# A change to a kernel

A Trainium2 kernel in Tile for eight cores. Each change is traced through the code before it is run; then its result is given, and at the end why.

## The inputs

From the reference program:

~~~python
D_MODEL = 1024
BATCH = 1
SEQ = 1024
DEPTH = 2
MIX_WIDTH = D_MODEL
ATT_WIDTH = MIX_WIDTH // 2
FOURIER_WIDTH = MIX_WIDTH - ATT_WIDTH
N_HEADS = 8
HEAD_DIM = ATT_WIDTH // (2 * N_HEADS)
V_HEAD_DIM = 2 * HEAD_DIM
N_FGROUPS = 4
FGROUP_DIM = FOURIER_WIDTH // N_FGROUPS
IN_COLS = 3 * ATT_WIDTH + FOURIER_WIDTH
D_FF = ((8 * D_MODEL + 3 * 256 - 1) // (3 * 256)) * 256
Q_BLOCK = 128
LN_EPS = 1e-5
SUBLN_EPS = 1e-5
ALPHA = (2.0 * DEPTH) ** 0.25
BETA = (8.0 * DEPTH) ** -0.25
LAMBDA_STD = 0.1
kernel_name = 'hymba_diffattn_fnet_deepnorm_encoder'
_drawn_inputs = setup_float32
def setup_float32(seed: int = 0) -> dict:
    key = jax.random.key(0)
    ks = jax.random.split(key, 16)
    f32 = jnp.float32
    nrm = lambda k, shape: jax.random.normal(k, shape, f32)
    return {
        'x': nrm(ks[0], (BATCH, SEQ, D_MODEL)),
        'ln_in_g': 1.0 + 0.01 * nrm(ks[1], (D_MODEL,)),
        'ln_in_b': 0.01 * nrm(ks[2], (D_MODEL,)),
        'w_in': nrm(ks[3], (DEPTH, D_MODEL, IN_COLS)) * D_MODEL ** -0.5,
        'lam_params': LAMBDA_STD * nrm(ks[4], (DEPTH, 4, HEAD_DIM)),
        'subln_g': 1.0 + 0.01 * nrm(ks[5], (DEPTH, V_HEAD_DIM)),
        'w_f': nrm(ks[6], (DEPTH, N_FGROUPS, FGROUP_DIM, FGROUP_DIM)) * FGROUP_DIM ** -0.5,
        'b_f': 0.01 * nrm(ks[7], (DEPTH, FOURIER_WIDTH)),
        'w_o': nrm(ks[8], (DEPTH, MIX_WIDTH, D_MODEL)) * (MIX_WIDTH ** -0.5 * BETA),
        'ln1_g': 1.0 + 0.01 * nrm(ks[9], (DEPTH, D_MODEL)),
        'ln1_b': 0.01 * nrm(ks[10], (DEPTH, D_MODEL)),
        'w_gu': nrm(ks[11], (DEPTH, D_MODEL, 2 * D_FF)) * D_MODEL ** -0.5,
        'w_down': nrm(ks[12], (DEPTH, D_FF, D_MODEL)) * (D_FF ** -0.5 * BETA),
        'ln2_g': 1.0 + 0.01 * nrm(ks[13], (DEPTH, D_MODEL)),
        'ln2_b': 0.01 * nrm(ks[14], (DEPTH, D_MODEL)),
    }
def setup_float32(seed=0):
    import zlib
    import numpy as np
    out = dict(_drawn_inputs(seed))
    spreads = {}
    factors = {'ln_in_g': 4.741,
     'ln_in_b': 2.824,
     'lam_params': 4.736,
     'subln_g': 35.763,
     'b_f': 33.919,
     'ln1_g': 3.685,
     'ln1_b': 3.479,
     'ln2_g': 3.815,
     'ln2_b': 3.603}
    for name, (base, spread) in spreads.items():
        noise = np.random.default_rng([zlib.crc32(name.encode()), seed]).standard_normal(out[name].shape)
        drawn = base * np.exp(spread * noise) if base else spread * noise
        out[name] = __import__('jax').numpy.asarray(drawn.astype(out[name].dtype))
    for name, factor in factors.items():
        out[name] = (out[name] * factor).astype(out[name].dtype)
    return out
def setup_inputs():
    return {k: jnp.asarray(v).astype(jnp.bfloat16) for k, v in setup_float32(0).items()}
~~~

## The kernel

This version passes the check below.

~~~python
import math
import numpy as np
import concourse.bass as bass
from concourse import mybir
from concourse.libnrt import CoreAddress, get_dma_mask_from_physical
from concourse.replica_groups import logical_to_physical_core_id
BF = mybir.dt.bfloat16
H = mybir.dt.float16
F = mybir.dt.float32
FR = mybir.dt.float32r
AF = mybir.ActivationFunctionType
OP = mybir.AluOpType
AX = mybir.AxisListType
GROUPS = [list(range(8))]
ALPHA = (2.0 * 2) ** 0.25
EPS = 1e-5
NB = 12
def input_shard_spec():
    eight = ("core_a", "core_b", "hbm")
    return {
        "x": (None, eight, None),
        "w_f": (None, ("core_a", "core_b"), None, "hbm"),
        "b_f": (None, eight),
    }
def _tables():
    n = np.arange(1024)
    tt = np.arange(512).reshape(256, 2).T.reshape(512)
    ang = 2 * np.pi * ((np.outer(n[:512], tt)) % 1024) / 1024
    cs = np.stack([np.cos(ang) / 32, np.sin(ang) / 32])
    cs = cs.reshape(2, 4, 128, 512).transpose(2, 0, 1, 3).reshape(128, 2 * 4 * 512)
    m = np.arange(128)
    ang = 2 * np.pi * ((np.outer(m, m)) % 128) / 128
    cc = np.stack([np.cos(ang), np.sin(ang)]).transpose(1, 0, 2).reshape(128, 256) / math.sqrt(128)
    alt = np.where(n % 2 == 0, 1.0, -1.0).reshape(8, 128).T / 32
    ident = np.eye(128)
    small = np.concatenate([cc, ident, alt], 1).astype(np.float16)
    slopes = 2.0 ** -np.arange(1, 9)
    aug = np.zeros((8, 3, 3, 1024), np.float32)
    for c in range(8):
        s = slopes[c]
        aug[c, 1:, 0] = 1
        aug[c, 0, 1] = s * n
        aug[c, 0, 2] = 1
        aug[c, 1, 1] = -1
        aug[c, 1, 2] = s * n
        aug[c, 2, 1] = 1
        aug[c, 2, 2] = -s * n
    d = -2.0 * np.maximum(m[None, :] - m[:, None], 0)
    diag = np.stack([s * d for s in slopes]).astype(np.float16)
    return cs.astype(np.float16), small, aug, diag, ident.astype(np.float32)
def kernel(tc, ins, outs):
    nc = tc.nc
    V, S, G, T = nc.vector, nc.scalar, nc.gpsimd, nc.tensor
    cs_np, small_np, aug_np, diag_np, ident_np = _tables()
    cs_d = nc.inline_tensor(cs_np, name="cs_tab")
    small_d = nc.inline_tensor(small_np, name="small_tab")
    aug_d = nc.inline_tensor(aug_np, name="aug_tab")
    diag_d = nc.inline_tensor(diag_np, name="diag_tab")
    ident_d = nc.inline_tensor(ident_np, name="ident_tab")
    pid = nc.sync.partition_id()
    from contextlib import ExitStack, contextmanager
    with ExitStack() as es:
        cp = es.enter_context(tc.sbuf_pool(name="const", bufs=1))
        wp = es.enter_context(tc.sbuf_pool(name="wring", bufs=NB))
        ap = es.enter_context(tc.sbuf_pool(name="acts", bufs=1))
        tp = es.enter_context(tc.sbuf_pool(name="tmp", bufs=3))
        pp = es.enter_context(tc.psum_pool(name="psc", bufs=1))
        cur = [None]
        def bank(pool, tag, bufs, dt=F, cols=512):
            return pool.tile([128, cols], dt, tag=tag, bufs=bufs, name="ps" + tag)
        def bA():
            return bank(cur[0], "A", 3)
        def bB():
            return bank(cur[0], "B", 3)
        def bS():
            return bank(cur[0], "S", 3, F, 1024)
        def bC():
            return bank(pp, "C", 2)
        def bCh():
            return bank(pp, "C", 2, H, 1024)
        def phase(name):
            @contextmanager
            def f():
                with tc.psum_pool(name=name, bufs=1) as p:
                    cur[0] = p
                    yield
                cur[0] = None
            return f()
        pieces = {}
        gate = [None]
        def gated(d):
            if gate[0] is not None:
                tc.add_manual_dep(d.ins, gate[0].ins.name, mybir.DependencyInfo(mybir.DependencyClass.Sync, mybir.DependencyReason.DATA), reason="gate")
            return d
        def dma(out, in_):
            return gated(nc.sync.dma_start(out=out, in_=in_))
        def wtile(key):
            t = wp.tile([128, 4096], BF, tag="w", name="w")
            pieces[key] = t
            return t
        def load_in(l, half, q):
            w = ins["w_in"][l].rearrange("(k p) n -> p k n", p=128)
            t = wtile((l, half, q))
            if half == "qk":
                dma(out=t[:].rearrange("p (k n) -> p k n", k=4), in_=w[:, 4 * q:4 * q + 4, 0:1024])
            else:
                dma(out=t[:].rearrange("p (k n) -> p k n", k=8), in_=w[:, :, 1024 + 512 * q:1536 + 512 * q])
        def load_o(l):
            wa = ins["w_o"][l, 0:512].rearrange("(r p) n -> p r n", p=64)
            wf = ins["w_o"][l, 512:1024].rearrange("(r p) n -> p r n", p=64)
            for q in range(2):
                t = wtile((l, "o", q))
                tv = t[:].rearrange("p (k n) -> p k n", k=4)
                dma(out=tv[0:64], in_=wa[:, 4 * q:4 * q + 4, :])
                dma(out=tv[64:128], in_=wf[:, 4 * q:4 * q + 4, :])
        def load_ffn(l, k0, k1):
            seq = []
            wg = ins["w_gu"][l].rearrange("(k p) n -> p k n", p=128)
            wd = ins["w_down"][l].rearrange("(k p) n -> p k n", p=128)
            def gu(j):
                t = wtile((l, "gu", j))
                tv = t[:].rearrange("p (k n) -> p k n", k=8)
                dma(out=tv[:, :, 0:256], in_=wg[:, :, 256 * j:256 * j + 256])
                dma(out=tv[:, :, 256:512], in_=wg[:, :, 2816 + 256 * j:2816 + 256 * j + 256])
            def dn(i):
                t = wtile((l, "dn", i))
                n = min(4, 22 - 4 * i)
                dma(out=t[:, 0:n * 1024].rearrange("p (k n) -> p k n", k=n), in_=wd[:, 4 * i:4 * i + n, :])
            for i in range(6):
                seq += [(gu, j) for j in (2 * i, 2 * i + 1) if j < 11] + [(dn, i)]
            for f, i in seq[k0:k1]:
                f(i)
        bc = {}
        bcsrc = {"in_g": ins["ln_in_g"][:], "in_b": ins["ln_in_b"][:]}
        for l in range(2):
            for n in ("ln1_g", "ln1_b", "ln2_g", "ln2_b"):
                bcsrc[f"{n}{l}"] = ins[n][l]
        def load_bc(*keys):
            for key in keys:
                t = ap.tile([128, 1024], BF, tag="bc", bufs=4, name="bc")
                dma(out=t[:], in_=bcsrc[key].unsqueeze(0).to_broadcast([128, 1024]))
                bc[key] = t
        xt = cp.tile([128, 1024], BF, name="xt")
        nc.sync.dma_start(out=xt[:], in_=ins["x"][0])
        wz = cp.tile([128, 512], BF, name="wz")
        V.memset(wz[:], 0.0)
        az = cp.tile([128, 1], F, name="az")
        S.activation(az[:], wz[:, 0:1], AF.Copy)
        load_bc("in_g", "in_b")
        identR = cp.tile([128, 128], FR, name="identR")
        ident32 = identR[:].bitcast(F)
        small = cp.tile([128, 392], H, name="small")
        nc.sync.dma_start(out=small[:], in_=small_d[:, :])
        load_in(0, "qk", 0)
        load_in(0, "qk", 1)
        QK3 = cp.tile([128, 3, 1024], FR, name="QK3")
        Q, KL, KR = QK3[:, 0, :], QK3[:, 1, :], QK3[:, 2, :]
        for eng, b, k in ((G, 32, slice(0, 3)), (V, 96, slice(0, 2)), (G, 96, slice(2, 3))):
            eng.memset(QK3[b:b + 32, k].bitcast(F), 0.0)
        for b in (32, 96):
            nc.sync.dma_start(out=QK3[b:b + 3].bitcast(F), in_=aug_d[bass.ds(pid, 1)].rearrange("o i r n -> (o r) i n"))
        D = cp.tile([128, 128], H, name="D")
        nc.sync.dma_start(out=D[:], in_=diag_d[bass.ds(pid, 1)].rearrange("o r n -> (o r) n"))
        lamt = cp.tile([128, 256], BF, name="lamt")
        nc.sync.dma_start(out=lamt[:], in_=ins["lam_params"].rearrange("l a d -> (l a d)").unsqueeze(0).to_broadcast([128, 256]))
        wf_sb = cp.tile([128, 2, 64], BF, name="wf_sb")
        nc.sync.dma_start(out=wf_sb[:], in_=ins["w_f"].rearrange("l o c d -> c (l o) d"))
        nc.sync.dma_start(out=ident32, in_=ident_d[:, :])
        load_in(0, "vu", 0)
        prow = cp.tile([32, 128], BF, name="prow")
        G.memset(prow[:], 0.0)
        nc.sync.dma_start(out=prow[0:2, 0:64], in_=ins["subln_g"][:, :])
        nc.sync.dma_start(out=prow[0:2, 64:128], in_=ins["b_f"][:, :])
        nc.sync.dma_start(out=prow[2:4, 0:64], in_=ins["b_f"][:, :])
        CS = cp.tile([128, 2, 4, 512], H, name="CS")
        ident16 = small[:, 256:384]
        cch = small[:, 0:256].rearrange("p (a c) -> p a c", a=2)
        alt = small[:, 384:392]
        nhalf = cp.tile([128, 8], F, name="nhalf")
        G.memset(nhalf[:], -0.5)
        v1 = cp.tile([128, 8, 66], H, name="v1")
        G.memset(v1[:, :, 64:66], 1.0)
        v_sb = v1[:, :, 0:64]
        nmpad = []
        for i in range(2):
            t = cp.tile([128, 128], BF, name=f"nmpad{i}")
            G.memset(t[:], 0.0)
            nmpad.append(t)
        u_sb = cp.tile([128, 8, 128], H, name="u_sb")
        mixR = cp.tile([128, 8, 128], H, name="mixR")
        qsc = cp.tile([128, 1], F, name="qsc")
        V.memset(qsc[0:64, :], 32.0 ** -0.5)
        V.memset(qsc[64:128, :], 1.0)
        HALF = (slice(0, 512), slice(512, 1024))
        def halves(key):
            return [bc[key][:, h] for h in HALF]
        def warm(ps, n, lhsT, rhs):
            for _ in range(n):
                T.matmul(ps, lhsT=lhsT, rhs=rhs, start=True, stop=True)
        def ln_begin(zp, g, eps=EPS):
            st = tp.tile([128, 3, 6], F, name="st")
            for i, (c, n, z) in enumerate(zp):
                V.bn_stats(out=st[:, i, :], in_=z)
            mv = tp.tile([128, 2], F, name="mv")
            V.bn_aggr(out=mv[:], in_=st[:, 0:len(zp), :])
            ve = tp.tile([128, 1], F, name="ve")
            V.tensor_scalar(out=ve[:], in0=mv[:, 1:2], scalar1=eps, scalar2=None, op0=OP.add)
            rs = tp.tile([128, 1], F, name="rs")
            G.tensor_tensor(out=rs[:], in0=ve[:], in1=nhalf[:, 0:1], op=OP.pow)
            A = ap.tile([128, 1024], F, name="A")
            def centre(i):
                for c, n, z in zp:
                    if c // 512 == i:
                        V.scalar_tensor_tensor(out=A[:, c:c + n], in0=z, scalar=mv[:, 0:1], in1=g[i][:, c - 512 * i:c - 512 * i + n], op0=OP.subtract, op1=OP.mult)
            def scaled_half():
                nb = tp.tile([128, 1], F, name="nb")
                V.scalar_tensor_tensor(out=nb[:], in0=mv[:, 0:1], scalar=-1.0, in1=rs[:], op0=OP.mult, op1=OP.mult)
                xh = ap.tile([128, 512], H, name="xh")
                for c, n, z in zp:
                    if c >= 512:
                        S.activation(xh[:, c - 512:c - 512 + n], z, AF.Identity, scale=rs[:], bias=nb[:])
                return xh
            return A, rs, centre, scaled_half
        def ln_end(out, ln, b, i, first=True):
            A, rs, centre, _ = ln
            if first:
                centre(i)
            V.scalar_tensor_tensor(out=out[:, HALF[i]], in0=A[:, HALF[i]], scalar=rs[:], in1=b[i], op0=OP.mult, op1=OP.add)
        def to_inproj(zh, g, b, eps=EPS):
            ln = ln_begin(zh, g, eps)
            hres = ap.tile([128, 1024], H, tag="hres", bufs=1, name="hres")
            hi = ap.tile([128, 8, 128], H, name="hi")
            for i in range(2):
                ln_end(hres, ln, b, i)
                ps = bCh()
                for k in range(4):
                    kt = 4 * i + k
                    T.transpose(ps[:, 128 * k:128 * k + 128], hres[:, 128 * kt:128 * kt + 128], ident16)
                S.activation(hi[:, 4 * i:4 * i + 4, :].rearrange("p k r -> p (k r)"), ps[:, 0:512], AF.Copy)
            return hi, hres
        def inproj(l, hi, first, mid):
            qk = ap.tile([128, 8, 128], FR, name="qk")
            banks = [bS(), bS()]
            for half in range(2):
                w = pieces[(l, "qk", half)][:].rearrange("p (k n) -> p k n", k=4)
                for s in range(8):
                    p = banks[s // 4]
                    o = 128 * (s % 4)
                    for k in range(4):
                        for side in range(2):
                            T.matmul(
                                p[64 * side:64 * side + 64, o:o + 128],
                                lhsT=w[:, k, 512 * side + 64 * s:512 * side + 64 * s + 64],
                                rhs=hi[:, 4 * half + k, :],
                                start=(half == 0 and s % 4 == 0 and k == 0),
                                stop=(half == 1 and s % 4 == 3 and k == 3),
                                skip_group_check=True,
                            )
            evac = S.activation(qk[:, 0:4, :].rearrange("p s r -> p (s r)"), banks[0][:, 0:512], AF.Copy, scale=qsc[:])
            V.tensor_scalar(out=qk[:, 4:8, :].rearrange("p s r -> p (s r)"), in0=banks[1][:, 0:512], scalar1=qsc[:], scalar2=None, op0=OP.mult)
            pat = "R p S f -> S p R f"
            v3 = lambda t, b: t[b:b + 32, :].rearrange("p (r f) -> p r f", r=8)
            with tc.collective(replica_groups=GROUPS, shared_outs=[v1[:], QK3[:]], sems=3) as cc:
                n = [0, 0]
                for m, dst, p0 in ((0, Q, 0), (0, KL, 64), (1, KR, 64)):
                    for c in range(2):
                        n[m] += cc.remote_dma_broadcast_einops(v3(dst, 64 * c), qk[p0 + 32 * c:p0 + 32 * c + 32], remote_sem=cc.sems[m], rearrange=pat)
                if l == 0:
                    gate[0] = cc.last_trigger
                    load_in(0, "vu", 1)
                    gate[0] = None
                first()
                pv = bS()[:, 0:512]
                if l == 0:
                    warm(pv, 7, wz[:, 0:128], wz[:])
                w = pieces[(l, "vu", 0)][:].rearrange("p (k n) -> p k n", k=8)
                for kt in range(8):
                    T.matmul(pv, lhsT=hi[:, kt, :], rhs=w[:, kt, :], start=kt == 0, stop=kt == 7)
                vs = ap.tile([128, 8, 64], H, name="vs")
                S.activation(vs[:], pv.rearrange("p (s d) -> p s d", s=8), AF.Copy)
                mid()
                cc.wait_inc(cc.sems[0], n[0], acquire=[QK3[:, 0:2]])
                m = cc.remote_dma_broadcast_einops(v_sb, vs[:], remote_sem=cc.sems[2], rearrange=pat)
                gate[0] = cc.last_trigger
                load_o(l)
                if l == 0:
                    for a in range(2):
                        dma(out=CS[:, a].rearrange("p k n -> p (k n)"), in_=cs_d[:, 2048 * a:2048 * a + 2048])
                else:
                    load_bc("ln1_g1", "ln1_b1", "ln2_g1", "ln2_b1")
                gate[0] = None
                cc.wait_inc(cc.sems[1], n[1], acquire=[QK3[:, 2:3]])
                cc.wait_inc(cc.sems[2], m, acquire=[v1[:]])
        def uproj(l, hi, part, st):
            pu = st["pu"]
            w = pieces[(l, "vu", 1)][:].rearrange("p (k n) -> p k n", k=8)
            for kt in (2 * part, 2 * part + 1):
                T.matmul(pu, lhsT=hi[:, kt, :], rhs=w[:, kt, :], start=kt == 0, stop=kt == 7)
            if part < 3:
                return
            us = ap.tile([128, 8, 128], H, name="us")
            usv = us[:].rearrange("p (g h) c -> p g h c", h=2)
            S.activation(usv[:, :, 0, :], pu.rearrange("p (g c) -> p g c", g=4), AF.Copy)
            G.tensor_copy(usv[:, :, 1, :], usv[:, :, 0, :])
            with tc.collective(replica_groups=GROUPS, shared_outs=[u_sb[:]], sems=1) as cc:
                n = cc.remote_dma_broadcast_einops(u_sb[:], us[:], remote_sem=cc.sems[0], rearrange="R p S f -> S p R f")
                gate[0] = cc.last_trigger
                cc.wait_inc(cc.sems[0], n, acquire=[u_sb[:]])
            if l == 0:
                load_bc("ln1_g0", "ln1_b0", "ln2_g0", "ln2_b0")
            load_ffn(l, 0, 4 if l == 0 else 5)
            gate[0] = None
        def fourier_weights(l):
            ab = ap.tile([128, 2, 128], H, tag="ab", bufs=2, name="ab")
            ps = bC()
            for i in range(2):
                T.matmul(ps[:, 64 * i:64 * i + 64], lhsT=cch[:, i, :], rhs=wf_sb[:, l, :], start=True, stop=True)
            for i in range(2):
                V.tensor_scalar(out=ab[:, 0, 64 * i:64 * i + 64], in0=ps[:, 0:64], scalar1=1.0 / ALPHA, scalar2=None, op0=OP.mult)
                V.tensor_scalar(out=ab[:, 1, 64 * i:64 * i + 64], in0=ps[:, 64:128], scalar1=(2.0 * i - 1) / ALPHA, scalar2=None, op0=OP.mult)
            return ab
        def attention(l, ab, mixT, hi, hres):
            hi4 = hi[:, 0:4, :].rearrange("p k r -> p (k r)")
            st = {}
            def fourier_f():
                uf = ap.tile([128, 2, 4, 128], H, name="uf")
                G.tensor_tensor(out=uf[:, 0], in0=u_sb[:, 0:4, :], in1=u_sb[:, 4:8, :], op=OP.add)
                G.tensor_tensor(out=uf[:, 1], in0=u_sb[:, 0:4, :], in1=u_sb[:, 4:8, :], op=OP.subtract)
                st["uf"] = uf
            def fourier_g(a):
                uf = st["uf"]
                if a == 0:
                    st["g"] = ap.tile([128, 1025], H, name="g")
                g = st["g"]
                pg = bC()
                if a:
                    p6 = bS()
                    for kt in range(4):
                        T.matmul(p6[:, 0:1], lhsT=uf[:, 0, kt, :], rhs=alt[:, kt:kt + 1], start=kt == 0, stop=kt == 3)
                for e in range(2):
                    o = slice(256 * e, 256 * e + 256)
                    for kt in range(4):
                        T.matmul(pg[:, o], lhsT=uf[:, e, kt, :], rhs=CS[:, a, kt, o], start=kt == 0 and e == 0, stop=kt == 3 and e == 1, skip_group_check=True)
                if a:
                    S.activation(g[:, 512:1024], pg[:], AF.Copy)
                    S.activation(g[:, 1024:1025], p6[:, 0:1], AF.Copy)
                else:
                    V.tensor_copy(g[:, 0:512], pg[:])
            def fourier_y():
                g = st["g"]
                b0, b1 = pT[0:64, 2 + l:3 + l], pT[64:128, l:l + 1]
                m = mixT[64:128].rearrange("p s r -> p (s r)")
                py = bS()
                ev, od, p6 = py[:, 0:256], py[:, 512:768], py[:, 768:769]
                for p, e in ((ev, 0), (od, 1)):
                    for a in range(2):
                        T.matmul(p, lhsT=ab[:, a, :], rhs=g[:, 512 * a + 256 * e:512 * a + 256 * e + 256], start=a == 0, stop=a == 1, skip_group_check=True)
                T.matmul(p6, lhsT=ab[:, 0, :], rhs=g[:, 1024:1025], start=True, stop=True, skip_group_check=True)
                for e, p in ((0, ev), (1, od)):
                    S.activation(m[:, e:512:2], p[0:64], AF.Identity, bias=b0)
                    S.activation(m[:, 1022 + e:512:-2], p[64:128, 1 - e:256], AF.Identity, bias=b1)
                S.activation(m[:, 512:513], p6[64:128], AF.Identity, bias=b1)
            def nat(t, h):
                if h == 0:
                    st["nm", t] = tp.tile([128, 2, 2], BF, name="nm")
                ps = bS()
                q = slice(128 * t, 128 * t + 128)
                lo_, hi_, mid = 512 * h, 512 * h + 512, 128 * t + 128
                diag = t // 4 == h
                for c in range(2):
                    if diag:
                        o = 512 * c + 128 * (t % 4)
                        T.matmul(ps[:, o:o + 128], lhsT=ident16, rhs=D[:], start=True, stop=False, skip_group_check=True)
                seg = []
                if mid > lo_:
                    seg.append((KL, lo_, min(hi_, mid)))
                if mid < hi_:
                    seg.append((KR, max(lo_, mid), hi_))
                for i, (kk, a, b) in enumerate(seg):
                    for c in range(2):
                        r = slice(64 * c, 64 * c + 64)
                        T.matmul(ps[:, 512 * c + a - lo_:512 * c + b - lo_], lhsT=Q[r, q], rhs=kk[r, a:b], start=i == 0 and not diag, stop=i == len(seg) - 1, skip_group_check=True)
                st["n", t, h] = ps
            def rowmax(t, h):
                nm = st["nm", t]
                V.tensor_reduce(out=nm[:, h, :], in_=st["n", t, h][:].rearrange("p (c k) -> p c k", c=2), axis=AX.X, op=OP.max, negate=True)
                if h == 1:
                    V.tensor_tensor(out=nmpad[t % 2][:, 32:128:64], in0=nm[:, 0, :], in1=nm[:, 1, :], op=OP.min)
            def copymax(t, h):
                if h == 0:
                    st["cb", t] = ap.tile([128, 2, 1024], BF, name="cb")
                S.activation(st["cb", t][:, :, 512 * h:512 * h + 512], st["n", t, h][:].rearrange("p (c k) -> p c k", c=2), AF.Copy)
            def copymax2(t):
                junk = ap.tile([128, 1024], BF, name="cbj")
                for c in range(2):
                    V.tensor_scalar(out=junk[:], in0=st["cb", t][:, c, :], scalar1=-1.0, scalar2=3e38, op0=OP.mult, op1=OP.min, accum_out=nmpad[t % 2][:, 32 + 64 * c:33 + 64 * c])
            def qaug(blk):
                W = 128 * len(blk)
                q0 = 128 * blk[-1]
                ps = bC()
                T.matmul(ps[:, 0:W], lhsT=identR[:], rhs=Q[:, q0:q0 + W], start=True, stop=False, skip_group_check=True)
                for t in blk:
                    o = 128 * t - q0
                    T.matmul(ps[:, o:o + 128], lhsT=nmpad[t % 2][:], rhs=ident16, start=False, stop=t == blk[-1], skip_group_check=True)
                qa = tp.tile([128, 256], FR, tag="qa", bufs=2, name="qa")
                S.activation(qa[:, 0:W], ps[:, 0:W], AF.Copy)
                P = ap.tile([128, 4096], H, tag="P", bufs=2, name="P")
                J = 512 // W
                P = P[:, 0:16 * W].rearrange("p (u c j q) -> p u c j q", c=2, j=J, q=W)
                for t in blk:
                    st["blk", t] = qa, P, J, 128 * t - q0
                st["qa", blk] = qa, P, J, q0, W
            def expT(blk, u):
                qa, P, J, q0, W = st["qa", blk]
                ps = bS()
                first = [True, True]
                def mm(c, out, **kw):
                    T.matmul(out, start=first[c], skip_group_check=True, **kw)
                    first[c] = False
                for j in range(J):
                    kt = J * u + j
                    if kt in blk:
                        for c in range(2):
                            o = 512 * c + W * j + 128 * kt - q0
                            mm(c, ps[:, o:o + 128], lhsT=D[:], rhs=ident16, stop=False)
                for j in range(J):
                    kt = J * u + j
                    nr = min(max(128 * kt - q0, 0), W)
                    for kk, a, b in ((KR, 0, nr), (KL, nr, W)):
                        for c in range(2):
                            if a < b:
                                r = slice(64 * c, 64 * c + 64)
                                o = 512 * c + W * j
                                mm(c, ps[:, o + a:o + b], lhsT=kk[r, 128 * kt:128 * kt + 128], rhs=qa[r, a:b], stop=j == J - 1 and b == W)
                S.activation(P[:, u].rearrange("p c j q -> p (c j q)"), ps[:], AF.Exp)
            def pv(t, kts=range(8), pair=0):
                if 0 in kts:
                    st["pv", t] = st["pv", t + 1][:, 130:260] if pair == 1 else bS()[:] if pair else bC()[:]
                ps = st["pv", t]
                _, P, J, o = st["blk", t]
                for kt in kts:
                    for c in range(2):
                        T.matmul(ps[:, 65 * c:65 * c + 65], lhsT=P[:, kt // J, c, kt % J, o:o + 128], rhs=v1[:, kt, 0:65], start=kt == 0 and c == 0, stop=kt == 7 and c == 1, skip_group_check=True)
            def on_tile(t):
                on = st.setdefault("on", {})
                if t // 2 not in on:
                    on[t // 2] = tp.tile([128, 2, 64], H, name="on")
                return st["on"][t // 2][:, t % 2, :]
            def post(t):
                pvw = st["pv", t][:, 0:130].rearrange("p (c d) -> p c d", c=2)
                e = tp.tile([128, 1], F, name="e")
                cf = tp.tile([128, 1], F, name="cf")
                t1 = tp.tile([128, 64], F, name="t1")
                o = tp.tile([128, 64], F, name="o")
                pvs = tp.tile([128, 2, 65], F, name="pvs")
                V.tensor_copy(pvs[:], pvw)
                r1 = tp.tile([128, 1], F, name="r1")
                V.reciprocal(r1[:], pvw[:, 1, 64:65])
                l0 = pvs[:, 0, 64:65]
                G.tensor_scalar(out=cf[:], in0=r1[:], scalar1=l0, scalar2=neglam[:, l:l + 1], op0=OP.mult, op1=OP.mult)
                G.tensor_scalar(out=t1[:], in0=pvs[:, 1, 0:64], scalar1=cf[:], scalar2=None, op0=OP.mult)
                G.tensor_tensor(out=o[:], in0=t1[:], in1=pvs[:, 0, 0:64], op=OP.add)
                G.tensor_scalar(out=e[:], in0=l0, scalar1=l0, scalar2=EPS, op0=OP.mult, op1=OP.mult)
                st["o", t] = o, e
            def post2(t):
                o, e = st["o", t]
                ss = tp.tile([128, 1], F, name="ss")
                junk = tp.tile([128, 64], F, name="junk")
                S.activation(junk[:], o[:], AF.Square, accum_out=ss[:])
                ve = tp.tile([128, 1], F, name="ve2")
                rs = tp.tile([128, 1], F, name="rs2")
                G.tensor_scalar(out=ve[:], in0=ss[:], scalar1=1.0 / 64, scalar2=e[:], op0=OP.mult, op1=OP.add)
                G.tensor_tensor(out=rs[:], in0=ve[:], in1=nhalf[:, 0:1], op=OP.pow)
                G.tensor_scalar(out=on_tile(t), in0=o[:], scalar1=rs[:], scalar2=None, op0=OP.mult)
            def fast(*ts):
                w = {}
                ve2, rs2 = (tp.tile([128, 2], F, name=nm) for nm in ("ve2", "rs2"))
                for i, t in enumerate(ts):
                    pvw = st["pv", t][:, 0:130].rearrange("p (c d) -> p c d", c=2)
                    w[t] = (pvw, pvw[:, 0, 64:65], pvw[:, 1, 64:65]) + tuple(tp.tile([128, n], F, name=nm) for n, nm in ((64, "t1"), (65, "o65"), (65, "junk"))) + tuple(x[:, i:i + 1] for x in (ve2, rs2))
                for t in ts:
                    pvw, l0, l1, t1, o, junk, ve, rs = w[t]
                    V.tensor_scalar(out=t1[:], in0=pvw[:, 1, 0:64], scalar1=l0, scalar2=neglam[:, l:l + 1], op0=OP.mult, op1=OP.mult)
                for t in ts:
                    pvw, l0, l1, t1, o, junk, ve, rs = w[t]
                    V.tensor_scalar(out=o[:, 64:65], in0=l0, scalar1=l1, scalar2=(64 * EPS) ** 0.5, op0=OP.mult, op1=OP.mult)
                for t in ts:
                    pvw, l0, l1, t1, o, junk, ve, rs = w[t]
                    V.scalar_tensor_tensor(out=o[:, 0:64], in0=pvw[:, 0, 0:64], scalar=l1, in1=t1[:], op0=OP.mult, op1=OP.add)
                for t in ts:
                    pvw, l0, l1, t1, o, junk, ve, rs = w[t]
                    V.scalar_tensor_tensor(out=junk[:], in0=o[:], scalar=1.0 / 64, in1=o[:], op0=OP.mult, op1=OP.mult, accum_out=ve)
                n = len(ts)
                G.tensor_tensor(out=rs2[:, 0:n], in0=ve2[:, 0:n], in1=nhalf[:, 0:n], op=OP.pow)
                for t in ts:
                    st["f", t] = w[t][4], w[t][7]
            def fast2(*ts):
                for t in ts:
                    o, rs = st["f", t]
                    V.tensor_scalar(out=on_tile(t), in0=o[:, 0:64], scalar1=rs, scalar2=None, op0=OP.mult)
            def oT(j, act=False):
                ps = bCh() if j < 2 else bank(cur[0], "S", 3, H, 2048)
                for t in range(2):
                    T.transpose(ps[0:64, 128 * t:128 * t + 128], st["on"][j][:, t, :], ident16)
                out = mixT[0:64, 2 * j:2 * j + 2, :].rearrange("p s r -> p (s r)")
                if act:
                    S.activation(out, ps[0:64, 0:256], AF.Copy, scale=gsub[:, l:l + 1])
                else:
                    V.tensor_scalar(out=out, in0=ps[0:64, 0:256], scalar1=gsub[:, l:l + 1], scalar2=None, op0=OP.mult)
            def oT32():
                ps = bank(cur[0], "S", 3, H, 2048)
                for t in range(4, 8):
                    T.transpose(ps[0:64, 128 * t - 512:128 * t - 384], st["on"][t // 2][:, t % 2, :], ident16)
                S.activation(mixT[0:64, 4:8, :].rearrange("p s r -> p (s r)"), ps[0:64, 0:512], AF.Copy, scale=gsub[:, l:l + 1])
            def zwarm(n):
                st["z1"] = bS()
                warm(st["z1"][:, 0:512], n, ident16, hi4)
            def alpha(half):
                z = st["z1"] if half else bS()
                zp = [(0, 512, z[:, 0:512])] if half == 0 else [(512, 256, z[:, 0:256]), (768, 256, z[:, 512:768])]
                for c, n, p in zp:
                    T.matmul(p, lhsT=ident16, rhs=hres[:, c:c + n], start=True, stop=False, skip_group_check=True)
                st.setdefault("z", []).extend(zp)
            def warm_z(n):
                warm(st["z1"][:, 0:512], n, ident16, hi4)
            def swarm(n):
                warm(bS()[:, 0:512], n, ident16, hi4)
            def dummy(n):
                if "pu" not in st:
                    st["pu"] = bC()[:]
                warm(st["pu"], n, ident16, hi4)
            E = mybir.EngineType
            with tc.manual_schedule(engines={E.PE, E.Activation, E.DVE, E.Pool}):
                B7, B65, B43, B21, B0 = (7,), (6, 5), (4, 3), (2, 1), (0,)
                main = {
                    4: [(copymax2, 6), (qaug, B7), (expT, B7, 0)],
                    5: [(expT, B7, 1)],
                    6: [(qaug, B65)],
                    7: [(expT, B65, 0)],
                    8: [(expT, B65, 1)],
                    9: [(expT, B65, 2)],
                    10: [(qaug, B43), (expT, B65, 3)],
                    11: [(expT, B43, 0), (post2, 7)],
                    12: [(expT, B43, 1)],
                    13: [(expT, B43, 2)],
                    14: [(qaug, B21), (expT, B43, 3)],
                    15: [(expT, B21, 0), (post2, 6)],
                    16: [(expT, B21, 1)],
                }
                extra = {
                    0: [(dummy, 1)],
                    1: [(dummy, 1)],
                    2: [(dummy, 1)],
                    3: [(dummy, 1)],
                    4: [(dummy, 1)],
                    5: [(uproj, l, hi, 0, st)],
                    6: [(uproj, l, hi, 1, st)],
                    7: [(uproj, l, hi, 2, st)],
                    8: [(uproj, l, hi, 3, st)],
                    9: [(pv, 7)],
                    10: [(post, 7)],
                    11: [(pv, 6), (fourier_f,)],
                    12: [(post, 6), (pv, 5)],
                    13: [(post, 5)],
                    15: [(qaug, B0), (pv, 4), (pv, 3, range(8), 1), (fast, 4, 3)],
                    17: [(expT, B21, 2), (post2, 5), (expT, B21, 3), (expT, B0, 0), (fourier_g, 0), (expT, B0, 1), (fast2, 4, 3), (fourier_g, 1), (pv, 2), (fast, 2), (oT32,), (pv, 1, range(8), 2), (pv, 0)],
                    18: [(fast, 1, 0), (fourier_y,), (fast2, 2)],
                    19: [(alpha, 0), (zwarm, 2), (oT, 1), (warm_z, 2), (fast2, 1, 0), (oT, 0)],
                    21: [(alpha, 1), (swarm, 3)],
                }
                if l == 0:
                    extra[4].append((setup2,))
                for k in range(22):
                    if k < 16:
                        nat(7 - k // 2, k % 2)
                        (copymax if k // 2 == 1 else rowmax)(7 - k // 2, k % 2)
                    if k == 16:
                        for f, *a in main[16]:
                            f(*a)
                    for f, *a in extra.get(k - 1, ()):
                        f(*a)
                    if k < 16:
                        for f, *a in main.get(k, ()):
                            f(*a)
                for f, *a in extra[21]:
                    f(*a)
            return st["z"]
        def oproj(l, zb, mixT):
            pat = "R p S f -> S p R f"
            with tc.collective(replica_groups=GROUPS, shared_outs=[mixR[:]], sems=1) as cc:
                n = cc.remote_dma_broadcast_einops(mixR[64:128], mixT[64:128], remote_sem=cc.sems[0], rearrange=pat)
                n += cc.remote_dma_broadcast_einops(mixR[0:64], mixT[0:64], remote_sem=cc.sems[0], rearrange=pat)
                trig = cc.last_trigger
                cc.wait_inc(cc.sems[0], n, acquire=[mixR[:]])
            for c, n, z in zb:
                for r in range(8):
                    w = pieces[(l, "o", r // 4)][:].rearrange("p (k n) -> p k n", k=4)
                    T.matmul(z, lhsT=mixR[:, r, :], rhs=w[:, r % 4, c:c + n], start=False, stop=r == 7, skip_group_check=True)
            warm(bS()[:, 0:512], 9, mixR[:, 0, :], mixR[:, 0:4, :].rearrange("p k r -> p (k r)"))
            return zb, trig
        def ffn(l, ln):
            b = halves(f"ln1_b{l}")
            t16 = ap.tile([128, 1024], H, name="t16")
            h1T = ap.tile([128, 8, 128], H, name="h1T")
            with tc.manual_schedule(engines={mybir.EngineType.DVE}):
                A, rs, centre, scaled_half = ln
                centre(0)
                xh = scaled_half()
                for q in (0, 256):
                    V.scalar_tensor_tensor(out=t16[:, q:q + 256], in0=A[:, q:q + 256], scalar=rs[:], in1=b[0][:, q:q + 256], op0=OP.mult, op1=OP.add)
                V.tensor_tensor(out=xh[:], in0=xh[:], in1=bc[f"ln1_g{l}"][:, HALF[1]], op=OP.mult)
                V.tensor_tensor(out=t16[:, HALF[1]], in0=xh[:], in1=b[1], op=OP.add)
            es2.close()
            es3.enter_context(phase("pmm"))
            acc = [(c, n, bB()[:, 0:n]) for c, n in ((0, 512), (512, 256), (768, 256))]
            def turn(k0, n, eng):
                ps = bCh()
                for k in range(n):
                    kt = k0 + k
                    T.transpose(ps[:, 128 * k:128 * k + 128], t16[:, 128 * kt:128 * kt + 128], ident16)
                eng(h1T[:, k0:k0 + n, :].rearrange("p k r -> p (k r)"), ps[:, 0:128 * n])
            def gu_mm(j, p, kts):
                w = pieces[(l, "gu", j)][:].rearrange("p (k n) -> p k n", k=8)
                for kt in kts:
                    T.matmul(p[:], lhsT=h1T[:, kt, :], rhs=w[:, kt, :], start=kt == 0, stop=kt == 7)
            def gu(j):
                p = bA()
                gu_mm(j, p, range(0, 4))
                if j == 0:
                    turn(4, 4, V.tensor_copy)
                    for c, n, z in acc:
                        T.matmul(z, lhsT=ident16, rhs=t16[:, c:c + n], start=True, stop=False, skip_group_check=True)
                gu_mm(j, p, range(4, 8))
                th = tp.tile([128, 256], F, tag="th", bufs=2, name="th")
                S.activation(th[:], p[:, 0:256], AF.Tanh, scale=0.5)
                x1 = tp.tile([128, 256], F, tag="x1", bufs=2, name="x1")
                V.scalar_tensor_tensor(out=x1[:], in0=th[:], scalar=1.0, in1=p[:, 0:256], op0=OP.add, op1=OP.mult)
                act = tp.tile([128, 256], H, name="act")
                V.scalar_tensor_tensor(out=act[:], in0=x1[:], scalar=0.5 / ALPHA, in1=p[:, 256:512], op0=OP.mult, op1=OP.mult)
                return act
            def tr(j):
                ps = bCh()
                for i in range(2):
                    T.transpose(ps[:, 128 * i:128 * i + 128], acts[j][:, 128 * i:128 * i + 128], ident16)
                aT = tp.tile([128, 256], H, name="aT")
                S.activation(aT[:], ps[:, 0:256], AF.Copy)
                aTs[j] = aT
            def down(j, which=(0, 1, 2)):
                for i in range(2):
                    kt = 2 * j + i
                    w = pieces[(l, "dn", kt // 4)][:].rearrange("p (k n) -> p k n", k=4)
                    for x in which:
                        c, n, p = acc[x]
                        T.matmul(p, lhsT=aTs[j][:, 128 * i:128 * i + 128], rhs=w[:, kt % 4, c:c + n], start=False, stop=kt == 21, skip_group_check=True)
            acts, aTs = {}, {}
            with tc.manual_schedule(engines={mybir.EngineType.PE, mybir.EngineType.DVE}):
                for k in (0, 2):
                    turn(k, 2, lambda o, i: S.activation(o, i, AF.Copy))
                for j in range(11):
                    acts[j] = gu(j)
                    if j >= 1:
                        tr(j - 1)
                    if 2 <= j < 10:
                        down(j - 2)
                down(8, (0,))
                down(9, (0,))
                tr(10)
                down(8, (1, 2))
                down(10, (0,))
                down(9, (1, 2))
                down(10, (1,))
                down(10, (2,))
                if l == 0:
                    warm(bA()[:], 14, h1T[:, 0, :], h1T[:, 0:4, :].rearrange("p k r -> p (k r)"))
            return acc
        abs_ = []
        def setup():
            nonlocal neglam
            abs_.extend(fourier_weights(k) for k in range(2))
            lsum = cp.tile([128, 4], F, name="lsum")
            lprod = cp.tile([128, 4, 32], F, name="lprod")
            lv = lamt[:].rearrange("p (m k d) -> p m k d", m=4, k=2)
            V.tensor_tensor(out=lprod[:], in0=lv[:, :, 0, :], in1=lv[:, :, 1, :], op=OP.mult)
            V.tensor_reduce(out=lsum[:], in_=lprod[:], axis=AX.X, op=OP.add)
            lexp = cp.tile([128, 2, 2], F, name="lexp")
            S.activation(lexp[:].rearrange("p a b -> p (a b)"), lsum[:], AF.Exp)
            neglam = cp.tile([128, 2], F, name="neglam")
            V.tensor_tensor(out=neglam[:], in0=lexp[:, :, 1], in1=lexp[:, :, 0], op=OP.subtract)
            for k in range(2):
                li = 0.8 - 0.6 * math.exp(-0.3 * k)
                V.tensor_scalar(out=neglam[:, k:k + 1], in0=neglam[:, k:k + 1], scalar1=-li, scalar2=None, op0=OP.add)
        def setup2():
            nonlocal gsub, pT
            prow32 = cp.tile([32, 128], F, name="prow32")
            G.tensor_copy(prow32[:], prow[:])
            pps = bC()
            T.transpose(pps[:, 0:32], prow32[:], ident32[0:32, 0:32])
            pT = cp.tile([128, 32], F, name="pT")
            S.activation(pT[:], pps[:, 0:32], AF.Copy, scale=1.0 / ALPHA)
            gsub = cp.tile([64, 2], F, name="gsub")
            for k in range(2):
                li = 0.8 - 0.6 * math.exp(-0.3 * k)
                G.tensor_scalar(out=gsub[:, k:k + 1], in0=pT[0:64, k:k + 1], scalar1=1.0 - li, scalar2=None, op0=OP.mult)
        neglam = gsub = pT = None
        es2, es3 = ExitStack(), ExitStack()
        es2.enter_context(phase("pattn"))
        warm(bC()[:], 13, wz[:, 0:128], wz[:])
        E3 = {mybir.EngineType.PE, mybir.EngineType.DVE, mybir.EngineType.Activation}
        with tc.manual_schedule(engines=E3):
            hi, hres = to_inproj([(512 * i, 512, xt[:, HALF[i]]) for i in range(2)], halves("in_g"), halves("in_b"))
            inproj(0, hi, setup, lambda: None)
        for l in range(2):
            mixT = ap.tile([128, 8, 128], H, name="mixT")
            zb = attention(l, abs_[l], mixT, hi, hres)
            zh, gate[0] = oproj(l, zb, mixT)
            load_ffn(l, 4 if l == 0 else 5, 17)
            if l == 0:
                for half, q in (("qk", 0), ("qk", 1), ("vu", 0), ("vu", 1)):
                    load_in(1, half, q)
            gate[0] = None
            ln = ln_begin(zh, halves(f"ln1_g{l}"), EPS / ALPHA**2)
            zh = ffn(l, ln)
            if l == 0:
                with tc.manual_schedule(engines=E3):
                    hi, hres = to_inproj(zh, halves("ln2_g0"), halves("ln2_b0"), EPS / ALPHA**2)
                    es3.close()
                    es2.enter_context(phase("pattn"))
                    inproj(1, hi, lambda: None, lambda: None)
        PARTS = [slice(c, c + 256) for c in range(0, 1024, 256)]
        evs = [wp.tile([128, 4096], BF, tag="w", name="w") for _ in PARTS]
        evs = [t[:, 0:8 * (c.stop - c.start)].rearrange("p (r f) -> p r f", r=8) for t, c in zip(evs, PARTS)]
        for t in evs:
            G.memset(t, 0.0)
        ln = ln_begin(zh, halves("ln2_g1"), EPS / ALPHA**2)
        yo = ap.tile([128, 1024], BF, name="yo")
        ov = outs[0][0].rearrange("(r p) f -> p r f", p=128)
        with tc.manual_schedule(engines={mybir.EngineType.DVE}):
            A, rs, centre, scaled_half = ln
            centre(0)
            xh = scaled_half()
            for c in PARTS[:2]:
                V.scalar_tensor_tensor(out=yo[:, c], in0=A[:, c], scalar=rs[:], in1=bc["ln2_b1"][:, c], op0=OP.mult, op1=OP.add)
            V.tensor_tensor(out=xh[:], in0=xh[:], in1=bc["ln2_g1"][:, HALF[1]], op=OP.mult)
            for c in PARTS[2:]:
                V.tensor_tensor(out=yo[:, c], in0=xh[:, c.start - 512:c.stop - 512], in1=bc["ln2_b1"][:, c], op=OP.add)
        es3.close()
        with tc.collective(replica_groups=GROUPS, shared_outs=evs, sems=len(PARTS)) as cc:
            for arm in tc.SwitchCoreId([mybir.EngineType.Pool, mybir.EngineType.SP], n=128):
                base = arm.logical - arm.logical % 8
                phys = [logical_to_physical_core_id(base + r, arm.node_id_4) for r in range(8)]
                me = arm.logical % 8
                if me == 0:
                    cc.wait_entry_barrier(synchronizes=evs)
                    total = sum(bin(get_dma_mask_from_physical(p, phys[0])).count("1") for p in phys[1:])
                    for h in HALF:
                        nc.sync.dma_start(out=ov[:, 0, h], in_=yo[:, h])
                    for i, (c, ev) in enumerate(zip(PARTS, evs)):
                        cc.wait_inc(cc.sems[i], total, acquire=[ev])
                        nc.sync.dma_start(out=ov[:, 1:8, c], in_=ev[:, 1:8, :])
                else:
                    root = CoreAddress.from_physical(phys[0])
                    mask = get_dma_mask_from_physical(phys[me], phys[0])
                    for i, (c, ev) in enumerate(zip(PARTS, evs)):
                        cc.remote_dma(ev[:, me, :], yo[:, c], remote_sem=cc.sems[i], pid=root.pnc, routing_id=root.rid, dma_engine_mask=mask)
~~~

## The check

Each version is built for the chip and then run in the instruction-level simulator with its race detector on. The run must end, and the outputs must be finite and agree with the reference within bounds. A version can fail by a data race, a semaphore race, a deadlock, NaN or inf, wrong values, a read of memory that it has not written, or a refusal by the build. The simulator fills memory that was never written with NaN and refuses most reads of bytes that still belong to an earlier tile. Tile gives a tile its slot at its first write; tiles of one tag take their slots in the order in which the code first writes them, while other ready work may be reordered; a deadlock over slots is found when the kernel is built.

## Change 1, to the kernel above

~~~diff
--- before.py
+++ after.py
@@ -146,7 +146,11 @@
         V.memset(wz[:], 0.0)
         az = cp.tile([128, 1], F, name="az")
         S.activation(az[:], wz[:, 0:1], AF.Copy)
-        load_bc("in_g", "in_b")
+        gb = cp.tile([1, 2, 1024], BF, name="gb")
+        nc.sync.dma_start(out=gb[:, 0, :], in_=bcsrc["in_g"].unsqueeze(0))
+        nc.sync.dma_start(out=gb[:, 1, :], in_=bcsrc["in_b"].unsqueeze(0))
+        ones = cp.tile([1, 128], BF, name="ones")
+        V.memset(ones[:], 1.0)
         identR = cp.tile([128, 128], FR, name="identR")
         ident32 = identR[:].bitcast(F)
         small = cp.tile([128, 392], H, name="small")
@@ -203,10 +207,8 @@
                 V.bn_stats(out=st[:, i, :], in_=z)
             mv = tp.tile([128, 2], F, name="mv")
             V.bn_aggr(out=mv[:], in_=st[:, 0:len(zp), :])
-            ve = tp.tile([128, 1], F, name="ve")
-            V.tensor_scalar(out=ve[:], in0=mv[:, 1:2], scalar1=eps, scalar2=None, op0=OP.add)
             rs = tp.tile([128, 1], F, name="rs")
-            G.tensor_tensor(out=rs[:], in0=ve[:], in1=nhalf[:, 0:1], op=OP.pow)
+            G.tensor_scalar(out=rs[:], in0=mv[:, 1:2], scalar1=eps, scalar2=-0.5, op0=OP.add, op1=OP.pow)
             A = ap.tile([128, 1024], F, name="A")
             def centre(i):
                 for c, n, z in zp:
@@ -230,13 +232,16 @@
             ln = ln_begin(zh, g, eps)
             hres = ap.tile([128, 1024], H, tag="hres", bufs=1, name="hres")
             hi = ap.tile([128, 8, 128], H, name="hi")
-            for i in range(2):
-                ln_end(hres, ln, b, i)
+            A, rs, centre, _ = ln
+            for k0, n in ((0, 2), (2, 2), (4, 4)):
+                c = slice(128 * k0, 128 * (k0 + n))
+                if k0 % 4 == 0:
+                    centre(k0 // 4)
+                V.scalar_tensor_tensor(out=hres[:, c], in0=A[:, c], scalar=rs[:], in1=b[k0 // 4][:, c.start % 512:c.start % 512 + 128 * n], op0=OP.mult, op1=OP.add)
                 ps = bCh()
-                for k in range(4):
-                    kt = 4 * i + k
-                    T.transpose(ps[:, 128 * k:128 * k + 128], hres[:, 128 * kt:128 * kt + 128], ident16)
-                S.activation(hi[:, 4 * i:4 * i + 4, :].rearrange("p k r -> p (k r)"), ps[:, 0:512], AF.Copy)
+                for k in range(n):
+                    T.transpose(ps[:, 128 * k:128 * k + 128], hres[:, 128 * (k0 + k):128 * (k0 + k) + 128], ident16)
+                S.activation(hi[:, k0:k0 + n, :].rearrange("p k r -> p (k r)"), ps[:, 0:128 * n], AF.Copy)
             return hi, hres
         def inproj(l, hi, first, mid):
             qk = ap.tile([128, 8, 128], FR, name="qk")
@@ -707,7 +712,13 @@
         warm(bC()[:], 13, wz[:, 0:128], wz[:])
         E3 = {mybir.EngineType.PE, mybir.EngineType.DVE, mybir.EngineType.Activation}
         with tc.manual_schedule(engines=E3):
-            hi, hres = to_inproj([(512 * i, 512, xt[:, HALF[i]]) for i in range(2)], halves("in_g"), halves("in_b"))
+            gbp = []
+            for i in range(2):
+                ps = bS()
+                for h in HALF:
+                    T.matmul(ps[:, h], lhsT=ones[:], rhs=gb[:, i, h], start=True, stop=True)
+                gbp.append([ps[:, h] for h in HALF])
+            hi, hres = to_inproj([(512 * i, 512, xt[:, HALF[i]]) for i in range(2)], *gbp)
             inproj(0, hi, setup, lambda: None)
         for l in range(2):
             mixT = ap.tile([128, 8, 128], H, name="mixT")
~~~

### Trace

**Step 1. The diff in order.**
- Hunk 1 removes `load_bc("in_g", "in_b")` (two tiles of tag `bc`) and adds `gb` [1, 2, 1024] BF, two row DMAs into it, and `ones` [1, 128] BF with a DVE memset.
- Hunk 2, in `ln_begin`, drops `ve` and merges the add and the power into one `G.tensor_scalar` from `mv[:, 1:2]` into `rs`.
- Hunk 3, in `to_inproj`, replaces two groups of four transposes with groups of 2, 2 and 4. It touches `hres`, `hi`, three `bCh()` tiles, and slices of `b`.
- Hunk 4 adds four K=1 matmuls into two `bS()` tiles and passes their halves as `g` and `b`.

**Step 2. Who else used the removed tiles.** Do other reads of `bc["in_g"]` or `bc["in_b"]` remain? Their only reader was the call with `halves("in_g"), halves("in_b")`, and hunk 4 replaces it. `bcsrc` is filled above the new lines, so `bcsrc["in_g"].unsqueeze(0)` is [1, 1024], which matches `gb[:, 0, :]`.

The `bc` ring has four slots. The first four tiles are now `ln1_g0, ln1_b0, ln2_g0, ln2_b0`. The four layer-1 tiles then need these slots in turn. Their load stands in `inproj(1, ...)`, after `to_inproj` has issued its reads of `ln2_g0` and `ln2_b0`, and the `ln1` reads are in the earlier `ffn(0)`. No reader that must release a slot stands behind the load.

**Step 3. Broadcast matmuls: shape and value.** For i=0, h=0:512, the operands are `lhsT=ones[:]` [1,128] and `rhs=gb[:, 0, 0:512]` [1,512], with output [128,512] fp32. The contraction has one term, 1.0·g, so each of 128 partitions receives g exactly. Both operands are bf16 in SBUF from partition 0. The second trip writes columns 512:1024, and i=1 does the same for b.

`bS()` is [128,1024] fp32, 4096 bytes, so two banks, and each half is exactly one 2 KiB bank. Each bank gets one matmul with `start=True`. The Trainium skill's PSUM page says such a start clears bits over the entire bank; no other open group lives there, so nothing is lost.

The first reads have writers: `V.memset(ones[:], 1.0)` covers all of `ones`, and the two DMAs cover all of `gb`. Tile orders PE after both.

**Step 4. PSUM slots: can the two held tiles block `inproj`?** Phase `pattn` uses tag S with 3 slots of two banks and `pp` holds tag C with 2 banks: 6 + 2 = 8 banks, unchanged.

First writes of S: g in slot 0, b in slot 1, `banks[0]` in slot 2, `banks[1]` in slot 0 again, `pv` in slot 1. The write of `banks[1]` (half 0, s=4) needs the reads of g finished; the last is `centre(1)`, at k0=4. On the manual PE order the k0=4 transposes come before `inproj`, and they themselves depend on the DVE op after `centre(1)`.

`pv` needs the last read of b, the k0=4 `scalar_tensor_tensor`, also earlier. DVE waits on the load of `xt`, the broadcast matmuls, `mv` and `rs`. The wait graph therefore runs one way, and a slot deadlock is excluded here.

**Step 5. DVE operands in PSUM.** The PSUM page allows a VectorE instruction at most one tensor input from PSUM. In layer 0 `centre` has `in0=z` from `xt` (SBUF) and `in1=g[i]` (PSUM): one. The second op has `in0=A` (SBUF) and `in1=b` (PSUM): one. The second call, at the end of layer 0, has z in PSUM but g and b from `halves("ln2_g0")` and `halves("ln2_b0")` in SBUF: one. `mv` and `rs` are pointer scalars in SBUF. Outputs go to SBUF, so narrow PSUM writes do not arise.

PE filling one bank while DVE reads another of the same tile is not a collision, and same-bank pairs are serialized by Tile's tracking.

**Step 6. The regrouped loop by numbers.**
- k0=0, n=2: c=0:256, `centre(0)` fills A 0:512, b[0][0:256], transposes kt 0 and 1 into ps 0:256, hi[0:2].
- k0=2: no centre, c=256:512, b[0][256:512], kt 2 and 3, hi[2:4].
- k0=4, n=4: c=512:1024, `centre(1)`, 512%512=0 gives b[1][0:512], kt 4..7, hi[4:8].

For the second call zp is (0,512), (512,256), (768,256). `centre(1)` takes both quarters, since 512//512 and 768//512 are 1, so A is complete before k0=4. All 1024 columns of `hres` and all eight of `hi` are written once.

Each ScalarE read spans exactly `ps[:, 0:128 * n]`, the columns transposed. Those are fp16 with even unit-step runs on 4-byte boundaries, the form in which transposes land where addressed. Three `bCh()` tiles rotate through two slots; the third waits for the first's evacuation, already issued on ScalarE.

**Step 7. The fused power.** Is (var + eps)^-0.5 still computed? `op0=OP.add` with `eps`, then `op1=OP.pow` with -0.5, gives the same value in fp32. `mv` and `rs` are SBUF, so GpSimd's ban on PSUM does not apply. `nhalf` remains defined and is still used in `post2` and `fast`.

All three users of `ln_begin` are affected alike, with `EPS / ALPHA**2` passed as a Python float. Whether `pow` with an immediate is accepted by a Pool `tensor_scalar`, the Trainium skill does not say; the printed code runs two-op `tensor_scalar` and `pow` on that engine, but separately. This stays a residual doubt.

**Step 8. SBUF space, because 4 KiB are added.** Reserved bytes per partition with 32-byte padding, before the change:
- const: `QK3` 12288, `CS` 8192, `xt`, `u_sb` and `mixR` 2048 each, `v1` 1056, `wz` 1024, `small` 800, the remaining small tiles 3680: 33184.
- wring: 12 × 8192 = 98304.
- acts: `P` 16384, `bc` 8192, `A`, `qk` and `cb` 4096 each, `g` 2080, ten tiles of 2048 (`hres`, `hi`, `us`, `uf`, `cbj`, `mixT`, `t16`, `h1T`, `yo` make nine).

Correction: the list of 2048-byte tiles has nine members, 18432; with `xh`, `vs`, `ab` at 1024 each, acts is 16384 + 8192 + 12288 + 2080 + 18432 + 3072 = 60448.
- tmp: `qa`, `th`, `x1` 2048 each, `act`, `aT` 1536 each, `pvs` 1632, `junk`, `o65` 864 each, `on`, `t1`, `o` 768 each, `st` 288, twelve small tags of 96: 16224.

The sum is 208160. The change adds 4096 + 256 and removes 96, giving 212416. The SBUF page gives about 208 KiB. It fits with about 400 bytes spare, unless the builder reserves more than the 16 KiB scratch.

**Step 9. Weighing.** No unordered access, missing writer, slot cycle or wrong index was found. The riskiest new access is DVE reading g and b from PSUM tiles whose slots `inproj` reuses. It is closed by the code order, in which the k0=4 reads precede `banks[1]` and `pv`. What remains is a refusal by the build, over the thin space margin or the fused `pow`. The forecast is a pass.

Verdict before the run: it passes the check (chance of passing: 78 in 100).

### Result

The version was refused by the build.

~~~text
AssertionError: tensor_scalar on nc.gpsimd: op0=add and op1=pow must each be one of bypass, add, subtract, mult, max, min, is_equal, is_gt, is_ge, is_le, is_lt, the Pool engine's TENSOR_SCALAR op set (neuron-cc: NCC_IXCG966 "Instruction engine check failed (Pool)"; a bit-vector op pair is a Vector-engine-only form there, NCC_IBIR766). not_equal and the bit-vector ops run on nc.vector.tensor_scalar; divide, pow, mod and abs_max on neither engine's tensor_scalar
~~~

## Trying a fix

The message refuses a Pool `tensor_scalar` whose pair is `op0=add` and `op1=pow`: `add` is in the listed set, `pow` is not, and the Vector engine's `tensor_scalar` does not take `pow` either. Hunk 2 wrote that pair in `ln_begin`, as `G.tensor_scalar(... scalar2=-0.5, op0=OP.add, op1=OP.pow)`. Step 7 of the trace left the form as a doubt. The replaced code took the power with `G.tensor_tensor` against `nhalf`, as `post2` and `fast` still do. This repair supplies var + eps as a tensor and raises it by `tensor_tensor`. Both operations stay on Pool, as in `post2`, so the DVE instruction that hunk 2 removed stays removed. The other printed `G.tensor_scalar` calls use only `mult` and `add`.

~~~diff
--- before.py
+++ after.py
@@ -209,5 +209,7 @@
             V.bn_aggr(out=mv[:], in_=st[:, 0:len(zp), :])
             rs = tp.tile([128, 1], F, name="rs")
-            G.tensor_scalar(out=rs[:], in0=mv[:, 1:2], scalar1=eps, scalar2=-0.5, op0=OP.add, op1=OP.pow)
+            ve = tp.tile([128, 1], F, name="ve")
+            G.tensor_scalar(out=ve[:], in0=mv[:, 1:2], scalar1=eps, scalar2=None, op0=OP.add)
+            G.tensor_tensor(out=rs[:], in0=ve[:], in1=nhalf[:, 0:1], op=OP.pow)
             A = ap.tile([128, 1024], F, name="A")
             def centre(i):
~~~

Pool now gets a lone `add`, which the message lists, and the `tensor_tensor` power that the passing kernel ran. Each partition of `ve` is written and read by the same Q7 core. The tag `ve` brings back 96 bytes, so step 8's sum becomes 212512 of about 212,800, with about 300 spare. A build fault that the refusal hid, in that margin or the one-row broadcast matmuls, is the main risk; a pass is likely. Chance of passing: 86 in 100.

The patched version passed the check.

The run confirms that the build accepts a lone `add` in a Pool `tensor_scalar` followed by the `tensor_tensor` power, and that the outputs meet the bounds; the patched version was not run on a chip. The patch cures the fault for the check. It gives up the single fused instruction and the 96 bytes of `ve`, and keeps the add off DVE. Putting the add back on `V` is another place to mend.

## Why change 1 failed

The deciding rule comes from the message: an operation is accepted per instruction and engine, and `pow` is on neither engine's `tensor_scalar`. What protected `ln_begin` before the change was that its power was a different instruction, a Pool `tensor_tensor` that reads its exponent from the `nhalf` tile, with the add kept apart from it.

On a chip. The build refuses this version, so no program exists and nothing reaches a chip.

The trace in hindsight. Step 7 met the right line and let it go. It kept "a residual doubt" over a Pool `tensor_scalar` with `pow`, and the doubt got little weight against the forecast of a pass.

The printed code gave a strong hint, not proof. Every `pow` in it is `G.tensor_tensor` with `nhalf`, a tile filled with -0.5 for that purpose alone. In the kernel's own `ln_begin` the `V.tensor_scalar` that computes `ve` leaves `scalar2=None`, yet the power is a separate instruction.

Step 8's ledger is loose. "Remaining small tiles 3680" and "twelve small tags of 96" are not itemised, and its spare bytes rest on them. The twelve is a miscount: before the change the code has eleven such tags (`mv`, `ve`, `rs`, `nb`, `nm`, `e`, `cf`, `r1`, `ss`, `ve2`, `rs2`), and only with eleven do the listed items add up to the 16224 that the trace gives. The patched version keeps `gb` and `ones` and restores `ve`, so space was no fault.

Step 7 is also inexact in having all three users pass `EPS / ALPHA**2`: the first `to_inproj` call leaves `eps` at its default `EPS`, which does not matter here.

To carry over. When a change fuses two operations into one `tensor_scalar`, check each of `op0` and `op1` against the set that the engine's `tensor_scalar` accepts; `pow` accepted in `tensor_tensor` on Pool does not carry over.
